# A change to a kernel

A Trainium2 kernel in raw Bass for eight cores. Each change is traced through the code before it is run; then its result is given, and at the end why.

## The inputs

From the reference program:

~~~python
D_MODEL = 1024
BATCH = 8
SEQ = 2048
DEPTH = 2
CHUNK = 64
PLE_DIM = 256
EPS = 1e-6
HG_HEADS = 4
HG_DK = 128
HG_DV = 128
HG_WIDTH = HG_HEADS * HG_DK
CONV_WIDTH = 512
CONV_K = 31
D_FF = 2816
FFN_CONV_K = 3
COL_Q = HG_WIDTH
COL_F = HG_WIDTH
COL_I = HG_HEADS * HG_DV
COL_OG = HG_HEADS * HG_DV
COL_GLU = 2 * CONV_WIDTH
COL_GATE = 2 * D_MODEL
SPLITS = tuple(int(v) for v in np.cumsum([COL_Q, COL_F, COL_I, COL_OG, COL_GLU, D_MODEL]))
IN_COLS = COL_Q + COL_F + COL_I + COL_OG + COL_GLU + COL_GATE
kernel_name = "hybrid_hgrn2_conformer_convffn_ple"
def setup_inputs(seed: int = 0) -> dict:
    key = jax.random.key(seed)
    ks = iter(jax.random.split(key, 32))
    nrm = lambda shape, scale: jax.random.normal(next(ks), shape, jnp.float32) * scale
    gain = lambda shape: 1.0 + nrm(shape, 0.01)
    return {
        "x": nrm((BATCH, SEQ, D_MODEL), 1.0),
        "p": nrm((DEPTH, BATCH, SEQ, PLE_DIM), 1.0),
        "g_mix": gain((DEPTH, D_MODEL)),
        "w_in": nrm((DEPTH, D_MODEL, IN_COLS), D_MODEL ** -0.5),
        "hg_lb_logits": nrm((DEPTH, HG_WIDTH), 0.5),
        "hg_norm_g": gain((DEPTH, HG_DV)),
        "w_br_a": nrm((DEPTH, HG_HEADS * HG_DV, D_MODEL), (HG_HEADS * HG_DV) ** -0.5),
        "b_glu": nrm((DEPTH, COL_GLU), 0.01),
        "conv_w": nrm((DEPTH, CONV_K, CONV_WIDTH), CONV_K ** -0.5),
        "conv_b": nrm((DEPTH, CONV_WIDTH), 0.01),
        "ln_g": gain((DEPTH, CONV_WIDTH)),
        "ln_b": nrm((DEPTH, CONV_WIDTH), 0.01),
        "w_br_b": nrm((DEPTH, CONV_WIDTH, D_MODEL), CONV_WIDTH ** -0.5),
        "w_out": nrm((DEPTH, D_MODEL, D_MODEL), D_MODEL ** -0.5),
        "g_ffn": gain((DEPTH, D_MODEL)),
        "w_up": nrm((DEPTH, D_MODEL, 2 * D_FF), D_MODEL ** -0.5),
        "ffn_conv_w": nrm((DEPTH, FFN_CONV_K, 2 * D_FF), FFN_CONV_K ** -0.5),
        "ffn_conv_b": nrm((DEPTH, 2 * D_FF), 0.01),
        "w_down": nrm((DEPTH, D_FF, D_MODEL), D_FF ** -0.5),
        "g_ple": gain((DEPTH, D_MODEL)),
        "w_ple_gate": nrm((DEPTH, D_MODEL, D_MODEL), D_MODEL ** -0.5),
        "w_ple_proj": nrm((DEPTH, PLE_DIM, D_MODEL), PLE_DIM ** -0.5),
        "g_final": gain((D_MODEL,)),
    }
~~~

## The kernel

This version passes the check below. Parts that the changes do not touch are left out, as marked.

~~~python
from contextlib import ExitStack
import numpy as np
import concourse.bass as bass
import concourse.mybir as mybir
from concourse.bass_utils import run_bass_kernel_spmd
F32 = mybir.dt.float32
BF16 = mybir.dt.bfloat16
AF = mybir.ActivationFunctionType
ALU = mybir.AluOpType
D = 1024
SEQ = 2048
T = 1024
NHALF = 2
DEPTH = 2
EPS = 1e-6
DFF = 2816
NCOL = 368
C_GMIX, C_GFFN, C_GPLE, C_GFIN, C_HGN, C_BGLU, C_CW, C_CB, C_LNG, C_LNB, C_FW, C_FB, C_LG0, C_LG1 = (
    0, 8, 16, 24, 32, 33, 41, 165, 169, 173, 177, 309, 353, 357)
NCONST = 128 + 128 + 512
ARENA = 77824
NSLOT = 5
class Tl:
    __slots__ = ("ap", "w", "r", "dsem", "dcnt", "name", "dead")
    def __init__(self, ap, name=""):
        self.ap = ap
        self.w = None
        self.r = {}
        self.dsem = None
        self.dcnt = 0
        self.name = name
        self.dead = False
class Bank:
    __slots__ = ("ap", "parts")
    def __init__(self, ap, parts):
        self.ap = ap
        self.parts = parts
# ... lines 38 to 44 left out
class Prog:
    ENG = ("pe", "act", "dve", "pool", "sp")
    def __init__(self, nc, es):
        self.nc = nc
        self.es = es
        self.q = {e: [] for e in self.ENG}
        self.cnt = {e: 0 for e in self.ENG}
        self.sem = {e: es.enter_context(nc.semaphore("s_" + e)) for e in self.ENG}
        self.seen = {e: {} for e in self.ENG}
        self.nsem = 0
    def new_sem(self):
        self.nsem += 1
        return self.es.enter_context(self.nc.semaphore("d%d" % self.nsem))
# ... lines 58 to 64 left out
    def _deps(self, eng, reads, writes):
        deps = {}
        def add(k, v):
# ... lines 68 to 82 left out
    def op(self, eng, fn, reads=(), writes=(), inc=True):
        self._wait(eng, self._deps(eng, reads, writes))
        if inc:
            self.cnt[eng] += 1
            c = self.cnt[eng]
            sem = self.sem[eng]
            self.q[eng].append(lambda e, fn=fn, sem=sem: fn(e).then_inc(sem, 1))
        else:
            c = self.cnt[eng] + 1
            self.q[eng].append(fn)
        for t in _flat(reads):
            if t.r.get(eng, 0) < c:
                t.r[eng] = c
        for t in _flat(writes):
            t.w = (eng, c)
            t.r = {}
    def dma(self, eng, fn, out_t=None, in_t=None, sem_t=None):
        reads = [in_t] if in_t is not None else []
        writes = [out_t] if out_t is not None else []
        self._wait(eng, self._deps(eng, reads, writes))
        st = out_t if out_t is not None else sem_t
        if st.dsem is None:
# ... lines 105 to 113 left out
    def run(self, block):
        q = self.q
        @block.tensor
        def _(e):
# ... lines 118 to 120 left out
        def _(e):
# ... lines 122 to 124 left out
        def _(e):
# ... lines 126 to 128 left out
        def _(e):
            for f in q["pool"]:
                f(e)
        @block.sync
        def _(e):
            for f in q["sp"]:
                f(e)
def build_nc(n_layers=DEPTH):
    nc = bass.Bass("TRN2", target_bir_lowering=False)
    dr = {}
    def din(name, shape):
        dr[name] = nc.dram_tensor(name, list(shape), F32, kind="ExternalInput").ap()
        return dr[name]
    xT = din("xT", [D, SEQ])
    pT = din("pT", [DEPTH, 256, SEQ])
    cvec_d = din("cvec", [DEPTH, 128, NCOL])
    const_d = din("consts", [128, NCONST])
    w_in = din("w_in", [DEPTH, D, 5120])
    w_br_a = din("w_br_a", [DEPTH, 512, D])
    w_br_b = din("w_br_b", [DEPTH, 512, D])
    w_out = din("w_out", [DEPTH, D, D])
    w_up = din("w_up", [DEPTH, D, 2 * DFF])
    w_down = din("w_down", [DEPTH, DFF, D])
    w_pg = din("w_ple_gate", [DEPTH, D, D])
    w_pp = din("w_ple_proj", [DEPTH, 256, D])
    outT = nc.dram_tensor("outT", [D, SEQ], F32, kind="ExternalOutput").ap()
    with ExitStack() as es:
        x_sb = es.enter_context(nc.sbuf_tensor("x_sb", [128, 8, SEQ], F32))
        h_sb = es.enter_context(nc.sbuf_tensor("h_sb", [128, 8, T], BF16))
        ws_sb = es.enter_context(nc.sbuf_tensor("ws_sb", [128, NSLOT, 4096], BF16))
        ar = es.enter_context(nc.sbuf_tensor("arena", [128, ARENA // 2], BF16))
        cv_sb = es.enter_context(nc.sbuf_tensor("cv_sb", [128, DEPTH, NCOL], F32))
        ident_sb = es.enter_context(nc.sbuf_tensor("ident", [128, 128], BF16))
        ones_sb = es.enter_context(nc.sbuf_tensor("ones", [128, 128], BF16))
        mask_sb = es.enter_context(nc.sbuf_tensor("mask", [128, 128], F32))
        smask_sb = es.enter_context(nc.sbuf_tensor("smask", [128, 512], F32))
        S32_sb = es.enter_context(nc.sbuf_tensor("S32", [128, 512], F32))
        uhalo_sb = es.enter_context(nc.sbuf_tensor("uhalo", [128, 4, 32], BF16))
# ... lines 167 to 173 stand in the diff
        block = es.enter_context(nc.Block())
        xt = [[[Tl(x_sb[:, kc, hf * T + t_ * 512:hf * T + (t_ + 1) * 512], "x%d_%d_%d" % (kc, hf, t_)) for t_ in range(2)]
               for hf in range(NHALF)] for kc in range(8)]
        xs = [[Bank(x_sb[:, kc, hf * T:(hf + 1) * T], xt[kc][hf]) for hf in range(NHALF)] for kc in range(8)]
        h = [[Tl(h_sb[:, kc, t_ * 512:(t_ + 1) * 512], "h%d_%d" % (kc, t_)) for t_ in range(2)] for kc in range(8)]
        slots = [Tl(ws_sb[:, i, :], "slot%d" % i) for i in range(NSLOT)]
        cv = [Tl(cv_sb[:, l, :], "cv%d" % l) for l in range(DEPTH)]
        ident = Tl(ident_sb[:], "ident")
        ones = Tl(ones_sb[:], "ones")
        mask = Tl(mask_sb[:], "mask")
        smask = Tl(smask_sb[:], "smask")
        S32 = Tl(S32_sb[:], "S32")
        uhalo = Tl(uhalo_sb[:], "uhalo")
        stash = Tl(stash_sb[:], "stash")
        lbt = Tl(lb_sb[:], "lb")
        lbc = Tl(lbc_sb[:], "lbc")
# ... lines 190 to 195 stand in the diff
        bank2 = [Bank(pss[k][:, :], (bank_t[2 * k], bank_t[2 * k + 1])) for k in range(4)]
        ring = {"one": list(range(8)), "two": [0, 1, 2, 3], "i1": 0, "i2": 0}
        def set_banks(one, two):
            ring["one"], ring["two"], ring["i1"], ring["i2"] = list(one), list(two), 0, 0
        def ps():
            t = bank1[ring["one"][ring["i1"] % len(ring["one"])]]
            ring["i1"] += 1
            return t
        def ps2():
            t = bank2[ring["two"][ring["i2"] % len(ring["two"])]]
            ring["i2"] += 1
            return t
        live = []
        def AR(off, nbytes, dtype=BF16, name=""):
            assert off % 4 == 0 and nbytes % 4 == 0 and off + nbytes <= ARENA, (name, off, nbytes)
            v = ar[:, off // 2:(off + nbytes) // 2]
            if dtype == F32:
                v = v.bitcast(F32)
            t = Tl(v, name)
            keep = []
            for (o, e_, old) in live:
                if o < off + nbytes and off < e_:
                    old.dead = True
                    for k, val in old.r.items():
                        if t.r.get(k, 0) < val:
                            t.r[k] = val
                    if old.w:
                        k, val = old.w
                        if t.r.get(k, 0) < val:
                            t.r[k] = val
                else:
                    keep.append((o, e_, old))
            live[:] = keep
            live.append((off, off + nbytes, t))
            return t
        def mm(out_t, out_ap, l_t, l_ap, r_t, r_ap, start, stop, inc):
            P.op("pe", lambda e: e.matmul(out_ap, l_ap, r_ap, start=start, stop=stop),
                 reads=[l_t, r_t], writes=[out_t], inc=inc)
        def act(out_t, out_ap, in_t, in_ap, func, bias=None, scale=None, rd=()):
            kw = {}
            if bias is not None:
                kw["bias"] = bias
            if scale is not None:
                kw["scale"] = scale
            P.op("act", lambda e: e.activation(out=out_ap, in_=in_ap, func=func, **kw),
                 reads=[in_t] + list(rd), writes=[out_t])
        def tt(out_t, out_ap, a_t, a_ap, b_t, b_ap, op, eng="dve"):
            P.op(eng, lambda e: e.tensor_tensor(out=out_ap, in0=a_ap, in1=b_ap, op=op),
                 reads=[a_t, b_t], writes=[out_t])
        def stt(out_t, out_ap, a_t, a_ap, scalar, b_t, b_ap, op0, op1, rd=()):
            P.op("dve", lambda e: e.scalar_tensor_tensor(out=out_ap, in0=a_ap, scalar=scalar, in1=b_ap, op0=op0, op1=op1),
                 reads=[a_t, b_t] + list(rd), writes=[out_t])
        def ts(out_t, out_ap, a_t, a_ap, s1, s2, op0, op1=None, rd=(), eng="dve"):
            if op1 is None:
                P.op(eng, lambda e: e.tensor_scalar(out=out_ap, in0=a_ap, scalar1=s1, scalar2=None, op0=op0),
                     reads=[a_t] + list(rd), writes=[out_t])
            else:
                P.op(eng, lambda e: e.tensor_scalar(out=out_ap, in0=a_ap, scalar1=s1, scalar2=s2, op0=op0, op1=op1),
                     reads=[a_t] + list(rd), writes=[out_t])
        def cp(out_t, out_ap, in_t, in_ap, eng="dve"):
            P.op(eng, lambda e: e.tensor_copy(out=out_ap, in_=in_ap), reads=[in_t], writes=[out_t])
        def mset(t, ap, val, eng="dve"):
            P.op(eng, lambda e: e.memset(ap, val), writes=[t])
# ... lines 259 to 274 left out
        def wrel(i):
            assert i == wstate["released"] + 1, (i, wstate)
            wstate["released"] = i
            w_emit_upto(i + NSLOT)
# ... lines 279 to 296 left out
        def plan_pass(l, stages):
            W = {}
# ... lines 299 to 330 left out
        def load_x(hf, t_):
            c0 = hf * T + t_ * 512
# ... lines 333 to 351 left out
        def lb_ap(l, hd):
            return lbs.ap[:, l, 1, hd:hd + 1], lbs.ap[:, l, 0, hd:hd + 1], lbs
        NSCR = 65536
        def norm_steps(l, hf, gcol, dst, act_only):
            nsq = [AR(NSCR + i * 1024, 1024, BF16, "nsq%d" % i) for i in range(8)]
            nrs = [AR(NSCR + 8192 + i * 2048, 2048, F32, "nrs%d" % i) for i in range(2)]
            ss = [None, None]
            def squares(t_):
                for kc in range(8):
                    xk = xt[kc][hf][t_]
                    if act_only or kc % 2 == 0:
                        act(nsq[kc], nsq[kc].ap, xk, xk.ap, AF.Square)
                    else:
                        tt(nsq[kc], nsq[kc].ap, xk, xk.ap, xk, xk.ap, ALU.mult)
            def sums(t_):
                ss[t_] = ps()
                for kc in range(8):
                    mm(ss[t_], ss[t_].ap, ones, ones.ap, nsq[kc], nsq[kc].ap, kc == 0, kc == 7, True)
            def root(t_):
                act(nrs[t_], nrs[t_].ap, ss[t_], ss[t_].ap, AF.Ln, bias=EPS, scale=1.0 / D)
                act(nrs[t_], nrs[t_].ap, nrs[t_], nrs[t_].ap, AF.Exp, scale=-0.5)
            def scaled(t_, k0):
                for kc in range(k0, k0 + 4):
                    stt(dst[kc][t_], dst[kc][t_].ap, xt[kc][hf][t_], xt[kc][hf][t_].ap, cv[l].ap[:, gcol + kc:gcol + kc + 1],
                        nrs[t_], nrs[t_].ap, ALU.mult, ALU.mult, rd=[cv[l]])
            squares(0)
            yield
            sums(0)
            squares(1)
            yield
            sums(1)
            root(0)
            root(1)
            yield
            scaled(0, 0)
            yield
            scaled(0, 4)
            yield
            scaled(1, 0)
            yield
            scaled(1, 4)
            yield
        def weave(main, side):
            for _ in main:
                if side is not None:
                    next(side, None)
            if side is not None:
                for _ in side:
                    pass
        def kview(st, k, ncol):
# ... lines 402 to 425 stand in the diff
            wfv, wqv = kview(wf, 8, 512), kview(wq, 8, 512)
            wv, wg = wtile(W["v"]), wtile(W["og"])
# ... lines 428 to 600 stand in the diff
                ucb, sqb = ucb2[t_], sqb2[t_]
                for cc in range(4):
                    cp(ucb[cc], ucb[cc].ap, uc32[cc], uc32[cc].ap[:, sl])
                    act(sqb[cc], sqb[cc].ap, uc32[cc], uc32[cc].ap[:, sl], AF.Square)
                p1 = bank1[6 - 2 * t_]
                for cc in range(4):
                    mm(p1, p1.ap, ones, ones.ap, ucb[cc], ucb[cc].ap, cc == 0, cc == 3, cc == 3)
                p2 = bank1[7 - 2 * t_]
                for cc in range(4):
                    mm(p2, p2.ap, ones, ones.ap, sqb[cc], sqb[cc].ap, cc == 0, cc == 3, cc == 3)
                lnp.append((p1, p2))
            for t_ in range(2):
                sl = slice(t_ * 512, (t_ + 1) * 512)
                p1, p2 = lnp[t_]
                mt, vt = mt2[t_], vt2[t_]
                act(mt, mt.ap, p1, p1.ap, AF.Identity, scale=1.0 / 512)
                tt(vt, vt.ap, mt, mt.ap, mt, mt.ap, ALU.mult)
                stt(vt, vt.ap, p2, p2.ap, 1.0 / 512, vt, vt.ap, ALU.mult, ALU.subtract)
                act(vt, vt.ap, vt, vt.ap, AF.Ln, bias=EPS)
                act(vt, vt.ap, vt, vt.ap, AF.Exp, scale=-0.5)
                for cc in range(4):
                    tt(uc32[cc], uc32[cc].ap[:, sl], uc32[cc], uc32[cc].ap[:, sl], mt, mt.ap, ALU.subtract)
# ... lines 623 to 628 stand in the diff
                wga, wgb, wbr = wtile(W["ga%d" % ob]), wtile(W["gb%d" % ob]), wtile(W["br%d" % ob])
                gav, gbv = kview(wga, 8, 512), kview(wgb, 8, 512)
                brav = wbr.ap[:, 0:2048].rearrange("p (k n) -> p k n", k=4)
                brbv = wbr.ap[:, 2048:4096].rearrange("p (k n) -> p k n", k=4)
                for oi in range(4):
                    oc = ob * 4 + oi
                    os_ = slice(oi * 128, (oi + 1) * 128)
                    sa, sb_, t1, t2 = gt[oi % 2]
                    pA, pC = ps2(), ps2()
                    for t_ in range(2):
                        sl = slice(t_ * 512, (t_ + 1) * 512)
                        for kc in range(8):
                            mm(pA, pA.ap[:, sl], wga, gav[:, kc, os_], h[kc][t_], h[kc][t_].ap, kc == 0, kc == 7, kc == 7)
# ... lines 642 to 648 stand in the diff
                    for t_ in range(2):
                        sl = slice(t_ * 512, (t_ + 1) * 512)
                        for kc in range(8):
                            mm(pB, pB.ap[:, sl], wgb, gbv[:, kc, os_], h[kc][t_], h[kc][t_].ap, kc == 0, kc == 7, kc == 7)
                    for t_ in range(2):
                        sl = slice(t_ * 512, (t_ + 1) * 512)
                        for kc in range(4):
                            mm(pD, pD.ap[:, sl], wbr, brbv[:, kc, os_], ucs[kc], ucs[kc].ap[:, sl], kc == 0, kc == 3, kc == 3)
                    act(sb_, sb_.ap, pB, pB.ap, AF.Sigmoid)
                    tt(t2, t2.ap, sb_, sb_.ap, pD, pD.ap, ALU.mult)
                    tt(y[oc], y[oc].ap, t1, t1.ap, t2, t2.ap, ALU.add)
                wrel(W["ga%d" % ob])
                wrel(W["gb%d" % ob])
                wrel(W["br%d" % ob])
            set_banks((6, 7), (0, 1, 2))
            for ob in range(2):
                wo = wtile(W["wo%d" % ob])
                wov = kview(wo, 8, 512)
                for oi in range(4):
                    oc = ob * 4 + oi
                    po = ps2()
                    for t_ in range(2):
                        sl = slice(t_ * 512, (t_ + 1) * 512)
                        for kc in range(8):
                            mm(po, po.ap[:, sl], wo, wov[:, kc, oi * 128:(oi + 1) * 128], y[kc], y[kc].ap[:, sl], kc == 0, kc == 7, kc == 7)
                    tt(xs[oc][hf], xs[oc][hf].ap, po, po.ap, xs[oc][hf], xs[oc][hf].ap, ALU.add)
                    yield
                wrel(W["wo%d" % ob])
        def ple_in(l, hf):
            pbt = AR(45056 + hf * 4096, 4096, BF16, "pb%d" % hf)
            pbv = pbt.ap.rearrange("p (k n) -> p k n", k=2)
            P.dma("pool", lambda e: e.dma_start(out=pbv, in_=pT[l, :, hf * T:(hf + 1) * T].rearrange("(k p) n -> p k n", p=128)), out_t=pbt)
            return pbt, pbv
        def ffn(l, hf, W, pb):
            cvl = cv[l]
            set_banks(range(8), range(4))
            actT = [AR(j * 2048, 2048, BF16, "act%d" % j) for j in range(22)]
            ZW = 1028
            Zg = [AR(45056 + i * ZW * 2, ZW * 2, BF16, "Zg%d" % i) for i in range(2)]
            Zv = [AR(45056 + (2 + i) * ZW * 2, ZW * 2, BF16, "Zv%d" % i) for i in range(2)]
            Zgh = [Tl(z.ap[:, 0:2], "Zgh") for z in Zg]
            Zvh = [Tl(z.ap[:, 0:2], "Zvh") for z in Zv]
            a1 = [[AR(53280 + (p_ * 2 + gv) * 4096, 4096, F32, "a1_%d%d" % (p_, gv)) for gv in range(2)] for p_ in range(2)]
            sgt = [AR(69664 + i * 2048, 2048, BF16, "fsg%d" % i) for i in range(2)]
            def ffn_finish(j):
                par = j % 2
                sg = sgt[par]
# ... lines 696 to 699 left out
            for g in range(6):
# ... lines 701 to 703 left out
                wgv, wvv = kview(wg_, 8, nco), kview(wv_, 8, nco)
                for ji in range(nj):
# ... lines 706 to 710 left out
                    for (gv, z, zh, wt_, wvw, jj) in ((0, zg, zgh, wg_, wgv, j), (1, zv, zvh, wv_, wvv, 22 + j)):
# ... lines 712 to 717 left out
                        pz = ps2()
                        for t_ in range(2):
                            sl = slice(t_ * 512, (t_ + 1) * 512)
# ... lines 721 to 723 left out
                        act(ac, ac.ap, pz, pz.ap, AF.Identity, bias=cvl.ap[:, C_FB + jj:C_FB + jj + 1],
                            scale=cvl.ap[:, wc + 2:wc + 3], rd=[cvl])
# ... lines 726 to 745 left out
            for cb in range(4):
# ... lines 747 to 749 left out
                for oi in range(2):
                    oc = cb * 2 + oi
                    os_ = slice(oi * 128, (oi + 1) * 128)
                    pd = ps2()
                    for t_ in range(2):
                        sl = slice(t_ * 512, (t_ + 1) * 512)
# ... lines 756 to 762 left out
        def alt_h():
            tiles = [[None, None] for _ in range(8)]
# ... lines 765 to 768 left out
        def ple(l, hf, W, h, pbt, pbv):
# ... lines 770 to 772 left out
            for ob in range(2):
                wg_, wp_ = wtile(W["pg%d" % ob]), wtile(W["pp%d" % ob])
                wgv, wpv = kview(wg_, 8, 512), kview(wp_, 2, 512)
                for oi in range(4):
                    oc = ob * 4 + oi
                    os_ = slice(oi * 128, (oi + 1) * 128)
                    sg, tp = sg2[oi % 2], tp2[oi % 2]
                    pg = ps2()
                    for t_ in range(2):
                        sl = slice(t_ * 512, (t_ + 1) * 512)
# ... lines 783 to 785 left out
                    for t_ in range(2):
                        sl = slice(t_ * 512, (t_ + 1) * 512)
# ... lines 788 to 796 left out
        def final_steps(hf):
# ... lines 798 to 815 left out
            for t_ in range(2):
                for kc in range(8):
# ... lines 818 to 822 left out
                    P.dma("sp", lambda e, o=o, dst=dst: e.dma_start(out=dst, in_=o.ap), in_t=o, sem_t=o)
# ... lines 824 to 826 left out
        for _ in norm_steps(0, 0, C_GMIX, h, False):
            pass
        P._wait("sp", {"act": P.cnt["act"]})
# ... lines 830 to 846 left out
        for _ in final_steps(1):
            pass
        P._wait("sp", {t.dsem: t.dcnt for t in out_tiles})
# ... lines 850 to 876 left out
    sm = np.ones((128, 512), np.float32)
# ... lines 878 to 904 left out
~~~

## The check

Each version is built for the chip and then run in the instruction-level simulator with its race detector on. The run must end, and the outputs must be finite and agree with the reference within bounds. A version can fail by a data race, a semaphore race, a deadlock, NaN or inf, wrong values, a read of memory that it has not written, or a refusal by the build. The simulator fills memory that was never written with NaN and refuses most reads of bytes that still belong to an earlier tile.

## Change 1, to the kernel above

~~~diff
--- before.py
+++ after.py
@@ -167,7 +167,7 @@
         stash_sb = es.enter_context(nc.sbuf_tensor("stash", [128, 44, 2], BF16))
         lb_sb = es.enter_context(nc.sbuf_tensor("lb", [128, 4, 4], F32))
         lbc_sb = es.enter_context(nc.sbuf_tensor("lbc", [128, 2, 4], F32))
-        hsm_sb = es.enter_context(nc.sbuf_tensor("hsm", [128, 3, 32], F32))
+        hsm_sb = es.enter_context(nc.sbuf_tensor("hsm", [128, 4, 32], F32))
         lbs_sb = es.enter_context(nc.sbuf_tensor("lbs", [128, 2, 2, 4], F32))
         pss = [es.enter_context(nc.psum_tensor("ps%d" % i, [128, 1024], F32)) for i in range(4)]
         P = Prog(nc, es)
@@ -190,6 +190,7 @@
         elc = Tl(hsm_sb[:, 0, :], "elc")
         emc = Tl(hsm_sb[:, 1, :], "emc")
         mm_ = Tl(hsm_sb[:, 2, :], "m")
+        fac = Tl(hsm_sb[:, 3, :], "fac")
         lbs = Tl(lbs_sb[:], "lbs")
         bank_t = [Tl(pss[i // 2][:, (i % 2) * 512:(i % 2 + 1) * 512], "bank%d" % i) for i in range(8)]
         bank1 = [Bank(t.ap, (t,)) for t in bank_t]
@@ -402,24 +403,28 @@
             return st.ap[:, 0:k * ncol].rearrange("p (k n) -> p k n", k=k)
         def mixer(l, hf, W):
             cvl = cv[l]
-            og_all = AR(0, 8192, BF16, "og")
-            ogv = og_all.ap.rearrange("p (h t) -> p h t", h=4)
             set_banks(range(8), range(4))
-            QT = [AR(16384 + hd * 2048, 2048, BF16, "QT%d" % hd) for hd in range(4)]
-            KT = [AR(24576 + hd * 2048, 2048, BF16, "KT%d" % hd) for hd in range(4)]
-            Vtok = [AR(32768 + j * 1024, 1024, BF16, "V%d" % j) for j in range(8)]
-            sogX = AR(40960, 8192, BF16, "sogX")
-            sogv = sogX.ap.rearrange("p (c h t) -> p c h t", c=8, h=4)
-            Ktok = [AR(49152 + i * 1024, 1024, BF16, "Ktok%d" % i) for i in range(2)]
-            Sb2 = [AR(51200 + i * 1024, 1024, BF16, "Sb%d" % i) for i in range(2)]
-            smT = [AR(53248 + i * 1024, 1024, BF16, "smT%d" % i) for i in range(2)]
-            Sp32 = AR(55296, 2048, F32, "Sp32")
+            sog = [AR(c * 1024, 1024, BF16, "sog%d" % c) for c in range(8)]
+            sogv = ar[:, 0:4096].rearrange("p (c h t) -> p c h t", c=8, h=4)
+            CB = 16384
+            QT = [AR(CB + c * 3072, 1024, BF16, "QT%d" % c) for c in range(8)]
+            KT = [AR(CB + c * 3072 + 1024, 1024, BF16, "KT%d" % c) for c in range(8)]
+            Vtok = [AR(CB + c * 3072 + 2048, 1024, BF16, "V%d" % c) for c in range(8)]
+            qkv = ar[:, CB // 2:CB // 2 + 12288].rearrange("p (c x h t) -> p c x h t", c=8, x=3, h=4)
+            Ktok = [AR(40960 + i * 1024, 1024, BF16, "Ktok%d" % i) for i in range(2)]
+            Sb2 = [AR(43008 + i * 1024, 1024, BF16, "Sb%d" % i) for i in range(2)]
+            smT = [AR(45056 + i * 1024, 1024, BF16, "smT%d" % i) for i in range(2)]
+            Sp = [S32, AR(47104, 2048, F32, "Sp1")]
+            osq_ = [AR(49152 + i * 1024, 1024, BF16, "osq%d" % i) for i in range(2)]
+            osd = AR(51200, 2048, F32, "osd")
+            ot_ = [AR(53248 + i * 2048, 2048, F32, "ot%d" % i) for i in range(2)]
             for i in range(2):
                 mset(smT[i], smT[i].ap.rearrange("p (h v) -> p h v", h=4)[64:128, :, 0:64], 0.0)
             tmp = [[AR(57344 + (s * 5 + i) * 2048, 2048, F32, "tmp%d_%d" % (s, i)) for i in range(5)] for s in range(2)]
             elc3 = elc.ap.rearrange("p (h c) -> p h c", h=4)
             emc3 = emc.ap.rearrange("p (h c) -> p h c", h=4)
             m3 = mm_.ap.rearrange("p (h c) -> p h c", h=4)
+            fac3 = fac.ap.rearrange("p (h c) -> p h c", h=4)
             if hf == 0:
                 mset(S32, S32.ap, 0.0)
             wf, wq = wtile(W["f"]), wtile(W["q"])
@@ -428,173 +433,195 @@
             wvv, wgv = kview(wv, 8, 512), kview(wg, 8, 512)
             def gate_ph1(hd, t_):
                 lb_a, oml_a, lb_t = lb_ap(l, hd)
-                A, G, B, C, Fq = tmp[(hd * 2 + t_) % 2]
+                A, G, B, C, Fq = tmp[hd % 2]
+                cs = slice(t_ * 4, (t_ + 1) * 4)
                 pf = ps()
                 for kc in range(8):
                     mm(pf, pf.ap, wf, wfv[:, kc, hd * 128:(hd + 1) * 128], h[kc][t_], h[kc][t_].ap, kc == 0, kc == 7, kc == 7)
                 pq = ps()
                 for kc in range(8):
                     mm(pq, pq.ap, wq, wqv[:, kc, hd * 128:(hd + 1) * 128], h[kc][t_], h[kc][t_].ap, kc == 0, kc == 7, kc == 7)
-                j = hd * 2 + t_
+                j = t_ * 4 + hd
+                pv = ps()
+                for kc in range(8):
+                    mm(pv, pv.ap, h[kc][t_], h[kc][t_].ap[:, hd * 128:(hd + 1) * 128], wv, wvv[:, kc, :], kc == 0, kc == 7, kc == 7)
                 pz = ps()
                 for kc in range(8):
                     mm(pz, pz.ap, wg, wgv[:, kc, hd * 128:(hd + 1) * 128], h[kc][t_], h[kc][t_].ap, kc == 0, kc == 7, kc == 7)
-                pv = ps()
-                for kc in range(8):
-                    mm(pv, pv.ap, h[kc][j // 4], h[kc][j // 4].ap[:, (j % 4) * 128:(j % 4 + 1) * 128], wv, wvv[:, kc, :], kc == 0, kc == 7, kc == 7)
                 act(A, A.ap, pf, pf.ap, AF.Tanh, scale=0.5)
                 act(Fq, Fq.ap, pq, pq.ap, AF.Silu)
-                act(sogX, sogv[:, t_ * 4:(t_ + 1) * 4, hd, :], pz, pz.ap.rearrange("p (c t) -> p c t", c=4), AF.Silu)
+                act(Bank(None, sog[cs]), sogv[:, cs, hd, :], pz, pz.ap.rearrange("p (c t) -> p c t", c=4), AF.Silu)
                 ts(A, A.ap, A, A.ap, oml_a, lb_a, ALU.mult, ALU.add, rd=[lb_t])
                 cp(Vtok[j], Vtok[j].ap, pv, pv.ap)
                 ts(G, G.ap, A, A.ap, -1.0, 1.0, ALU.mult, ALU.add)
             def gate_ph2(hd, t_):
-                sl = slice(t_ * 512, (t_ + 1) * 512)
-                A, G, B, C, Fq = tmp[(hd * 2 + t_) % 2]
+                A, G, B, C, Fq = tmp[hd % 2]
+                cs = slice(t_ * 4, (t_ + 1) * 4)
+                four = lambda t: t.ap.rearrange("p (c t) -> p c t", c=4)
                 act(B, B.ap, A, A.ap, AF.Ln)
                 P.op("dve", lambda e, C=C, B=B: e.tensor_tensor_scan(out=C.ap, data0=smask.ap, data1=B.ap, initial=0.0,
                                                                      op0=ALU.mult, op1=ALU.add),
                      reads=[smask, B], writes=[C])
-                c0 = t_ * 4
-                cp(mm_, m3[:, hd, c0:c0 + 4], C, C.ap[:, 63::128])
-                act(emc, emc3[:, hd, c0:c0 + 4], mm_, m3[:, hd, c0:c0 + 4], AF.Exp)
-                C3 = C.ap.rearrange("p (c t) -> p c t", c=4)
-                tt(C, C3, C, C3, mm_, m3[:, hd, c0:c0 + 4].unsqueeze(2).to_broadcast([128, 4, 128]), ALU.subtract)
+                cp(mm_, m3[:, hd, cs], C, C.ap[:, 63::128])
+                act(emc, emc3[:, hd, cs], mm_, m3[:, hd, cs], AF.Exp)
+                tt(C, four(C), C, four(C), mm_, m3[:, hd, cs].unsqueeze(2).to_broadcast([128, 4, 128]), ALU.subtract)
                 act(B, B.ap, C, C.ap, AF.Exp)
                 act(A, A.ap, C, C.ap, AF.Exp, scale=-1.0)
-                cp(elc, elc3[:, hd, c0:c0 + 4], B, B.ap[:, 127::128])
-                tt(QT[hd], QT[hd].ap[:, sl], Fq, Fq.ap, B, B.ap, ALU.mult)
-                tt(KT[hd], KT[hd].ap[:, sl], G, G.ap, A, A.ap, ALU.mult)
-            for hd in range(4):
-                gate_ph1(hd, 0)
-                gate_ph1(hd, 1)
-                gate_ph2(hd, 0)
-                gate_ph2(hd, 1)
+                cp(elc, elc3[:, hd, cs], B, B.ap[:, 127::128])
+                tt(Bank(None, QT[cs]), qkv[:, cs, 0, hd, :], Fq, four(Fq), B, four(B), ALU.mult)
+                tt(Bank(None, KT[cs]), qkv[:, cs, 1, hd, :], G, four(G), A, four(A), ALU.mult)
+            for t_ in range(2):
+                for hp_ in range(2):
+                    gate_ph1(2 * hp_, t_)
+                    gate_ph1(2 * hp_ + 1, t_)
+                    gate_ph2(2 * hp_, t_)
+                    gate_ph2(2 * hp_ + 1, t_)
+            tt(fac, fac3[:, :, 0:7], elc, elc3[:, :, 0:7], emc, emc3[:, :, 1:8], ALU.mult)
             wrel(W["f"])
             wrel(W["q"])
             wrel(W["v"])
             wrel(W["og"])
             UW = 1056
-            u = [AR(67584 + cc * UW * 2, UW * 2, BF16, "u%d" % cc) for cc in range(4)]
+            u = [AR(57344 + cc * UW * 2, UW * 2, BF16, "u%d" % cc) for cc in range(4)]
             sgt = [AR(8192 + i * 2048, 2048, F32, "sgt%d" % i) for i in range(2)]
             wa, wb = wtile(W["glua"]), wtile(W["glub"])
             wav, wbv = kview(wa, 8, 512), kview(wb, 8, 512)
-            for cc in range(4):
-                if hf == 0:
-                    mset(u[cc], u[cc].ap[:, 0:30], 0.0)
-                else:
-                    cp(u[cc], u[cc].ap[:, 0:30], uhalo, uhalo.ap[:, cc, 0:30])
-                for t_ in range(2):
-                    sl = slice(t_ * 512, (t_ + 1) * 512)
-                    pa = ps()
-                    for kc in range(8):
-                        mm(pa, pa.ap, wa, wav[:, kc, cc * 128:(cc + 1) * 128], h[kc][t_], h[kc][t_].ap, kc == 0, kc == 7, kc == 7)
-                    pg = ps()
-                    for kc in range(8):
-                        mm(pg, pg.ap, wb, wbv[:, kc, cc * 128:(cc + 1) * 128], h[kc][t_], h[kc][t_].ap, kc == 0, kc == 7, kc == 7)
-                    sg = sgt[(cc * 2 + t_) % 2]
-                    act(sg, sg.ap, pg, pg.ap, AF.Sigmoid, bias=cvl.ap[:, C_BGLU + 4 + cc:C_BGLU + 5 + cc], rd=[cvl])
-                    stt(u[cc], u[cc].ap[:, 30 + t_ * 512:30 + (t_ + 1) * 512], pa, pa.ap, cvl.ap[:, C_BGLU + cc:C_BGLU + cc + 1],
-                        sg, sg.ap, ALU.add, ALU.mult, rd=[cvl])
-                if hf == 0:
-                    cp(uhalo, uhalo.ap[:, cc, 0:30], u[cc], u[cc].ap[:, T:T + 30])
-            wrel(W["glua"])
-            wrel(W["glub"])
-            osq_ = [AR(57344 + i * 5120, 1024, BF16, "osq%d" % i) for i in range(2)]
-            osd_ = [AR(57344 + i * 5120 + 1024, 2048, F32, "osd%d" % i) for i in range(2)]
-            ot32_ = [AR(57344 + i * 5120 + 3072, 2048, F32, "ot32%d" % i) for i in range(2)]
-            pb = bank1
-            p_o = [pb[0], pb[1]]
-            p_scs = [pb[2], pb[3]]
-            p_kvs = [pb[4], pb[5]]
-            p_ss, p_tr = pb[6], pb[7]
+            uc32 = [None] * 4
+            def dg_tiles(off):
+                whole = AR(off, 7936, BF16, "dg")
+                out = [Tl(whole.ap[:, k * 128:(k + 1) * 128], "dgt%d" % k) for k in range(31)]
+                for t in out:
+                    t.r = dict(whole.r)
+                return whole, out
+            def build_dg(tiles, cc):
+                for k in range(31):
+                    ts(tiles[k], tiles[k].ap, ident, ident.ap, cvl.ap[:, C_CW + cc * 31 + k:C_CW + cc * 31 + k + 1], None, ALU.mult, rd=[cvl])
+            def fill_steps():
+                set_banks((5, 6, 7), ())
+                dg = [dg_tiles(65792), None]
+                build_dg(dg[0][1], 0)
+                for cc in range(4):
+                    if hf == 0:
+                        mset(u[cc], u[cc].ap[:, 0:30], 0.0)
+                    else:
+                        cp(u[cc], u[cc].ap[:, 0:30], uhalo, uhalo.ap[:, cc, 0:30])
+                    for t_ in range(2):
+                        pg = ps()
+                        for kc in range(8):
+                            mm(pg, pg.ap, wb, wbv[:, kc, cc * 128:(cc + 1) * 128], h[kc][t_], h[kc][t_].ap, kc == 0, kc == 7, kc == 7)
+                        sg = sgt[(cc * 2 + t_) % 2]
+                        act(sg, sg.ap, pg, pg.ap, AF.Sigmoid, bias=cvl.ap[:, C_BGLU + 4 + cc:C_BGLU + 5 + cc], rd=[cvl])
+                        yield
+                        pa = ps()
+                        for kc in range(8):
+                            mm(pa, pa.ap, wa, wav[:, kc, cc * 128:(cc + 1) * 128], h[kc][t_], h[kc][t_].ap, kc == 0, kc == 7, kc == 7)
+                        stt(u[cc], u[cc].ap[:, 30 + t_ * 512:30 + (t_ + 1) * 512], pa, pa.ap, cvl.ap[:, C_BGLU + cc:C_BGLU + cc + 1],
+                            sg, sg.ap, ALU.add, ALU.mult, rd=[cvl])
+                        yield
+                    if hf == 0:
+                        cp(uhalo, uhalo.ap[:, cc, 0:30], u[cc], u[cc].ap[:, T:T + 30])
+                wrel(W["glua"])
+                wrel(W["glub"])
+                dg[1] = dg_tiles(8192)
+                build_dg(dg[1][1], 1)
+                for cc in range(4):
+                    for t_ in range(2):
+                        sl = slice(t_ * 512, (t_ + 1) * 512)
+                        pc = ps()
+                        for k in range(31):
+                            tk = dg[cc % 2][1][k]
+                            mm(pc, pc.ap, tk, tk.ap, u[cc], u[cc].ap[:, t_ * 512 + k:t_ * 512 + k + 512], k == 0, k == 30, k == 30)
+                            if k % 8 == 7:
+                                yield
+                        if uc32[cc] is None:
+                            uc32[cc] = AR(CB + cc * 4096, 4096, F32, "uc32_%d" % cc)
+                        act(uc32[cc], uc32[cc].ap[:, sl], pc, pc.ap, AF.Identity, bias=cvl.ap[:, C_CB + cc:C_CB + cc + 1], rd=[cvl])
+                        yield
+                    if cc + 2 < 4:
+                        build_dg(dg[cc % 2][1], cc + 2)
+                for whole, tiles in dg:
+                    for tk in tiles:
+                        for kk, val in list(tk.r.items()) + ([tk.w] if tk.w else []):
+                            if whole.r.get(kk, 0) < val:
+                                whole.r[kk] = val
+            p_tr, p_sc, p_kv, p_o, p_ss = bank1[0:5]
             p_trb = p_tr.ap.bitcast(BF16)
-            S3v = S32.ap.rearrange("p (h v) -> p h v", h=4)
-            Sp3v = Sp32.ap.rearrange("p (h v) -> p h v", h=4)
-            def hg_pre(c):
-                cs = slice(c * 128, (c + 1) * 128)
-                kt, sm, p_sc, p_kv = Ktok[c % 2], smT[c % 2], p_scs[c % 2], p_kvs[c % 2]
-                for hd in range(4):
-                    P.op("pe", lambda e, hd=hd, cs=cs: e.transpose(p_trb[:, hd * 128:(hd + 1) * 128], KT[hd].ap[:, cs], ident.ap),
-                         reads=[KT[hd], ident], writes=[p_tr], inc=(hd == 3))
-                act(kt, kt.ap, p_tr, p_trb[:, 0:512], AF.Copy)
-                for hd in range(4):
-                    b0 = hd * 128
-                    t0_ = c * 128
-                    mm(p_sc, p_sc.ap[:, b0 + 64:b0 + 128], KT[hd], KT[hd].ap[:, cs], QT[hd], QT[hd].ap[:, t0_ + 64:t0_ + 128],
-                       True, True, False)
-                    mm(p_sc, p_sc.ap[0:64, b0:b0 + 64], KT[hd], KT[hd].ap[:, t0_:t0_ + 64], QT[hd], QT[hd].ap[:, t0_:t0_ + 64],
-                       True, True, hd == 3)
-                sm3 = sm.ap.rearrange("p (h v) -> p h v", h=4)
-                sc3 = p_sc.ap.rearrange("p (h v) -> p h v", h=4)
-                tt(sm, sm3[:, :, 64:128], p_sc, sc3[:, :, 64:128],
-                   mask, mask.ap[:, 64:128].unsqueeze(1).to_broadcast([128, 4, 64]), ALU.mult)
-                tt(sm, sm3[0:64, :, 0:64], p_sc, sc3[0:64, :, 0:64],
-                   mask, mask.ap[0:64, 0:64].unsqueeze(1).to_broadcast([64, 4, 64]), ALU.mult)
-                for hd in range(4):
-                    hs = slice(hd * 128, (hd + 1) * 128)
-                    mm(p_kv, p_kv.ap[:, hs], kt, kt.ap[:, hs], Vtok[c], Vtok[c].ap[:, hs], True, True, hd == 3)
-            def hg_rec(c):
-                cs = slice(c * 128, (c + 1) * 128)
-                sm, p_kv, po, Sb = smT[c % 2], p_kvs[c % 2], p_o[c % 2], Sb2[c % 2]
-                tt(Sp32, Sp3v, S32, S3v, emc, emc3[:, :, c:c + 1].to_broadcast([128, 4, 128]), ALU.mult)
-                act(Sb, Sb.ap, Sp32, Sp32.ap, AF.Copy)
-                tt(S32, S32.ap, p_kv, p_kv.ap, Sp32, Sp32.ap, ALU.add)
-                tt(S32, S3v, S32, S3v, elc, elc3[:, :, c:c + 1].to_broadcast([128, 4, 128]), ALU.mult)
-                for hd in range(4):
-                    hs = slice(hd * 128, (hd + 1) * 128)
-                    mm(po, po.ap[:, hs], Vtok[c], Vtok[c].ap[:, hs], sm, sm.ap[:, hs], True, False, False)
-                    mm(po, po.ap[:, hs], Sb, Sb.ap[:, hs], QT[hd], QT[hd].ap[:, cs], False, True, hd == 3)
-                osq, osd, ot32 = osq_[c % 2], osd_[c % 2], ot32_[c % 2]
-                act(osq, osq.ap, po, po.ap, AF.Square)
-                mm(p_ss, p_ss.ap, ones, ones.ap, osq, osq.ap, True, True, True)
-                act(osd, osd.ap, p_ss, p_ss.ap, AF.Ln, bias=EPS, scale=1.0 / 128)
-                act(osd, osd.ap, osd, osd.ap, AF.Exp, scale=-0.5)
-            def hg_post(c):
-                cs = slice(c * 128, (c + 1) * 128)
-                po, osd, ot32 = p_o[c % 2], osd_[c % 2], ot32_[c % 2]
-                stt(ot32, ot32.ap, po, po.ap, cvl.ap[:, C_HGN:C_HGN + 1], osd, osd.ap, ALU.mult, ALU.mult, rd=[cvl])
-                tt(og_all, ogv[:, :, cs], ot32, ot32.ap.rearrange("p (h t) -> p h t", h=4), sogX, sogv[:, c, :, :], ALU.mult)
-            hg_pre(0)
-            for c in range(8):
-                if c + 1 < 8:
-                    hg_pre(c + 1)
-                hg_rec(c)
-                if c >= 1:
-                    hg_post(c - 1)
-            hg_post(7)
-            dg = [AR(24832 + i * 7936, 7936, BF16, "dg%d" % i) for i in range(2)]
-            uc32 = [AR(40704 + cc * 4096, 4096, F32, "uc32_%d" % cc) for cc in range(4)]
-            dgt = [[Tl(dg[i].ap[:, k * 128:(k + 1) * 128], "dgt%d_%d" % (i, k)) for k in range(31)] for i in range(2)]
-            for i in range(2):
-                for k in range(31):
-                    dgt[i][k].r = dict(dg[i].r)
-            def build_dg(cc):
-                for k in range(31):
-                    tk = dgt[cc % 2][k]
-                    ts(tk, tk.ap, ident, ident.ap, cvl.ap[:, C_CW + cc * 31 + k:C_CW + cc * 31 + k + 1], None, ALU.mult, rd=[cvl])
-            build_dg(0)
-            build_dg(1)
-            for cc in range(4):
-                for t_ in range(2):
-                    sl = slice(t_ * 512, (t_ + 1) * 512)
-                    pc = ps()
-                    for k in range(31):
-                        tk = dgt[cc % 2][k]
-                        mm(pc, pc.ap, tk, tk.ap, u[cc], u[cc].ap[:, t_ * 512 + k:t_ * 512 + k + 512], k == 0, k == 30, k == 30)
-                    act(uc32[cc], uc32[cc].ap[:, sl], pc, pc.ap, AF.Identity, bias=cvl.ap[:, C_CB + cc:C_CB + cc + 1], rd=[cvl])
-                if cc + 2 < 4:
-                    build_dg(cc + 2)
-            for i in range(2):
-                for tk in dgt[i]:
-                    for kk, val in list(tk.r.items()) + ([tk.w] if tk.w else []):
-                        if dg[i].r.get(kk, 0) < val:
-                            dg[i].r[kk] = val
+            def rec_steps():
+                h3 = lambda ap: ap.rearrange("p (h v) -> p h v", h=4)
+                def keys(c):
+                    kt = Ktok[c % 2]
+                    for hd in range(4):
+                        hs = slice(hd * 128, (hd + 1) * 128)
+                        P.op("pe", lambda e, hs=hs: e.transpose(p_trb[:, hs], KT[c].ap[:, hs], ident.ap),
+                             reads=[KT[c], ident], writes=[p_tr], inc=(hd == 3))
+                    act(kt, kt.ap, p_tr, p_trb[:, 0:512], AF.Copy)
+                    for hd in range(4):
+                        b0 = hd * 128
+                        mm(p_sc, p_sc.ap[:, b0 + 64:b0 + 128], KT[c], KT[c].ap[:, b0:b0 + 128], QT[c], QT[c].ap[:, b0 + 64:b0 + 128],
+                           True, True, False)
+                        mm(p_sc, p_sc.ap[0:64, b0:b0 + 64], KT[c], KT[c].ap[:, b0:b0 + 64], QT[c], QT[c].ap[:, b0:b0 + 64],
+                           True, True, hd == 3)
+                    sm, sm3, sc3 = smT[c % 2], h3(smT[c % 2].ap), h3(p_sc.ap)
+                    tt(sm, sm3[:, :, 64:128], p_sc, sc3[:, :, 64:128],
+                       mask, mask.ap[:, 64:128].unsqueeze(1).to_broadcast([128, 4, 64]), ALU.mult)
+                    tt(sm, sm3[0:64, :, 0:64], p_sc, sc3[0:64, :, 0:64],
+                       mask, mask.ap[0:64, 0:64].unsqueeze(1).to_broadcast([64, 4, 64]), ALU.mult)
+                def outer(c):
+                    kt = Ktok[c % 2]
+                    for hd in range(4):
+                        hs = slice(hd * 128, (hd + 1) * 128)
+                        mm(p_kv, p_kv.ap[:, hs], kt, kt.ap[:, hs], Vtok[c], Vtok[c].ap[:, hs], True, True, hd == 3)
+                    a_, b_ = Sp[c % 2], Sp[(c + 1) % 2]
+                    tt(b_, b_.ap, p_kv, p_kv.ap, a_, a_.ap, ALU.add)
+                    fc = (fac, fac3[:, :, c:c + 1]) if c < 7 else (elc, elc3[:, :, 7:8])
+                    tt(b_, h3(b_.ap), b_, h3(b_.ap), fc[0], fc[1].to_broadcast([128, 4, 128]), ALU.mult)
+                    if c < 7:
+                        act(Sb2[(c + 1) % 2], Sb2[(c + 1) % 2].ap, b_, b_.ap, AF.Copy)
+                def rows(c):
+                    Sb, sm = Sb2[c % 2], smT[c % 2]
+                    for hd in range(4):
+                        hs = slice(hd * 128, (hd + 1) * 128)
+                        mm(p_o, p_o.ap[:, hs], Vtok[c], Vtok[c].ap[:, hs], sm, sm.ap[:, hs], True, False, False)
+                        mm(p_o, p_o.ap[:, hs], Sb, Sb.ap[:, hs], QT[c], QT[c].ap[:, hs], False, True, hd == 3)
+                    act(osq_[c % 2], osq_[c % 2].ap, p_o, p_o.ap, AF.Square)
+                    stt(ot_[c % 2], ot_[c % 2].ap, p_o, p_o.ap, cvl.ap[:, C_HGN:C_HGN + 1], sog[c], sog[c].ap, ALU.mult, ALU.mult, rd=[cvl])
+                def scale(c):
+                    mm(p_ss, p_ss.ap, ones, ones.ap, osq_[c % 2], osq_[c % 2].ap, True, True, True)
+                    act(osd, osd.ap, p_ss, p_ss.ap, AF.Ln, bias=EPS, scale=1.0 / 128)
+                    act(osd, osd.ap, osd, osd.ap, AF.Exp, scale=-0.5)
+                    tt(sog[c], sog[c].ap, ot_[c % 2], ot_[c % 2].ap, osd, osd.ap, ALU.mult)
+                tt(S32, h3(S32.ap), S32, h3(S32.ap), emc, emc3[:, :, 0:1].to_broadcast([128, 4, 128]), ALU.mult)
+                act(Sb2[0], Sb2[0].ap, S32, S32.ap, AF.Copy)
+                keys(0)
+                yield
+                outer(0)
+                yield
+                for c in range(8):
+                    if c + 1 < 8:
+                        keys(c + 1)
+                    yield
+                    rows(c)
+                    yield
+                    if c + 1 < 8:
+                        outer(c + 1)
+                    yield
+                    scale(c)
+                    yield
+            rec = rec_steps()
+            n_side = 34
+            n_main = 48
+            done = 0
+            for i, _ in enumerate(fill_steps()):
+                while done * n_main < (i + 1) * n_side:
+                    next(rec, None)
+                    done += 1
+            for _ in rec:
+                pass
             ucs = [AR(8192 + cc * 2048, 2048, BF16, "ucs%d" % cc) for cc in range(4)]
-            ucb2 = [[AR(57088 + t_ * 8192 + cc * 1024, 1024, BF16, "ucb%d_%d" % (t_, cc)) for cc in range(4)] for t_ in range(2)]
-            sqb2 = [[AR(61184 + t_ * 8192 + cc * 1024, 1024, BF16, "sqb%d_%d" % (t_, cc)) for cc in range(4)] for t_ in range(2)]
-            mt2 = [AR(16384 + t_ * 4096, 2048, F32, "mt%d" % t_) for t_ in range(2)]
-            vt2 = [AR(18432 + t_ * 4096, 2048, F32, "vt%d" % t_) for t_ in range(2)]
+            ucb2 = [[AR(57344 + t_ * 8192 + cc * 1024, 1024, BF16, "ucb%d_%d" % (t_, cc)) for cc in range(4)] for t_ in range(2)]
+            sqb2 = [[AR(61440 + t_ * 8192 + cc * 1024, 1024, BF16, "sqb%d_%d" % (t_, cc)) for cc in range(4)] for t_ in range(2)]
+            mt2 = [AR(40960 + t_ * 4096, 2048, F32, "mt%d" % t_) for t_ in range(2)]
+            vt2 = [AR(43008 + t_ * 4096, 2048, F32, "vt%d" % t_) for t_ in range(2)]
             lnp = []
             for t_ in range(2):
                 sl = slice(t_ * 512, (t_ + 1) * 512)
@@ -623,6 +650,7 @@
                     tt(uc32[cc], uc32[cc].ap[:, sl], uc32[cc], uc32[cc].ap[:, sl], vt, vt.ap, ALU.mult)
                     act(ucs[cc], ucs[cc].ap[:, sl], uc32[cc], uc32[cc].ap[:, sl], AF.Silu,
                         bias=cvl.ap[:, C_LNB + cc:C_LNB + cc + 1], scale=cvl.ap[:, C_LNG + cc:C_LNG + cc + 1], rd=[cvl])
+            set_banks(range(8), range(4))
             y = [AR(16384 + oc * 2048, 2048, BF16, "y%d" % oc) for oc in range(8)]
             gt = [[AR(32768 + (s * 4 + i) * 4096, 4096, F32, "gt%d_%d" % (s, i)) for i in range(4)] for s in range(2)]
             for ob in range(2):
@@ -642,7 +670,8 @@
                     for t_ in range(2):
                         sl = slice(t_ * 512, (t_ + 1) * 512)
                         for kc in range(4):
-                            mm(pC, pC.ap[:, sl], wbr, brav[:, kc, os_], og_all, ogv[:, kc, sl], kc == 0, kc == 3, kc == 3)
+                            mm(pC, pC.ap[:, sl], wbr, brav[:, kc, os_], Bank(None, sog[t_ * 4:(t_ + 1) * 4]), sogv[:, t_ * 4:(t_ + 1) * 4, kc, :],
+                               kc == 0, kc == 3, kc == 3)
                     act(sa, sa.ap, pA, pA.ap, AF.Sigmoid)
                     tt(t1, t1.ap, sa, sa.ap, pC, pC.ap, ALU.mult)
                     pB, pD = ps2(), ps2()
~~~

### Trace

1. The hunks, in order.
- Hunk 1: `hsm_sb` grows from 3 to 4 rows, 128 bytes more per partition.
- Hunk 2: new tile `fac` on row 3 of `hsm_sb`.
- Hunk 3: new arena map with per-chunk `sog`, `QT`, `KT`, `Vtok`, plus `Sp`, `osq_`, `osd`, `ot_`; view `fac3`.
- Hunk 4: gate loops reordered; `fac` computed; GLU and convolution become `fill_steps` on banks 5 to 7; the recurrence becomes `rec_steps` on banks 0 to 4; the two are interleaved 48 to 34; `u`, `dg`, `uc32`, `ucb2`, `sqb2`, `mt2`, `vt2` move.
- Hunk 5: `set_banks(range(8), range(4))` restored.
- Hunk 6: the `pC` matmul reads `sogv` in place of `ogv`.

2. SBUF total in bytes per partition: x 65536, h 16384, ws 40960, arena 77824, cv 2944, ident 256, ones 256, mask 512, smask 2048, S32 2048, uhalo 256, stash 176, lb 64, lbc 32, hsm 512, lbs 64. The sum is 209872. The Trainium skill, page "SBUF — State Buffer", gives about 208 KiB usable, 212992 bytes, so about 3 KiB remains.

3. Arena map. `sog` 0–8192; `sgt` 8192–12288; chunks 16384–40960 (12288 bf16 elements, as in `qkv`); `Ktok` to 43008; `Sb2` to 45056; `smT` to 47104; `Sp1` to 49152; `osq_` to 51200; `osd` to 53248; `ot_` to 57344; `tmp` 57344–77824. After the gates, `u` takes 57344–65792 and `dg[0]` 65792–73728. `dg[1]` takes 8192–16128 after the last read of `sgt` is emitted, and `t.r = dict(whole.r)` hands the old readers to each slice. No two live tiles overlap here.

4. Gate indices. With `t_`=0, `hd`=0, `j`=0 and tokens 0–127; with `t_`=1, `hd`=3, `j`=7 and columns 384–511 of `h[kc][1]`. `tmp[hd % 2]` alternates across the pair ph1, ph1, ph2, ph2, so neither set is rewritten before its ph2. All four heads of each chunk of `QT`, `KT` and `sog` are written before `rec_steps` starts. `fac3[:, :, 0:7]` is written after all eight columns of `elc` and `emc`; column 7 of `fac` is never read, since `c < 7` selects it.

5. Does `uc32` overwrite chunks that the recurrence still needs? Rec steps are numbered: 1 `keys(0)`, 2 `outer(0)`, then 3+4c `keys(c+1)`, 4+4c `rows(c)`, 5+4c `outer(c+1)`, 6+4c `scale(c)`, 34 in all. Fill yields number 16 + 8×4 = 48. After yield i, `done` is ceil((i+1)·34/48).
- `uc32[0]`, 16384–20480, covers chunk 0 and `QT[1]`. It is made after i=18, `done`=14; `rows(1)` is step 8.
- `uc32[1]`, 20480–24576, reaches `KT[2]`. i=26, `done`=20; `rows(2)` is step 12.
- `uc32[2]`, 24576–28672, ends with chunk 3. i=34, `done`=25; `rows(3)` is step 16.
- `uc32[3]`, 28672–32768, reaches `QT[5]`. i=42, `done`=31; `rows(5)` is step 24.
Each allocation follows the last reader, and `AR` copies `old.r` and `old.w` into the new tile, which orders the write.

6. The state arithmetic. The old code formed S' = S·emc[c], then S = (kv + S')·elc[c]. The new code keeps S' directly: `S32` is scaled by emc[0], and `outer(c)` multiplies by fac[c] = elc[c]·emc[c+1]. `outer(0)` reads `S32` and writes `Sp1`; `outer(3)` reads `Sp1` and writes `S32`; `outer(7)` reads `Sp1` and writes `S32` scaled by elc[7], the state the next half expects. `outer(c+1)` rewrites `Sb2[c % 2]` one step after `rows(c)` reads it. `keys(c+1)` rewrites the `smT` and `Ktok` last read by `rows(c-1)` and `outer(c-1)`. The product p_o·gain·sog·osd equals the old one.

7. Open accumulation groups. The convolution yields at k=7, 15, 23 with its group open in bank 5, 6 or 7, while `start=True` matmuls and transposes hit banks 0 to 4. The Trainium skill, page "PSUM — Partial Sum Buffer", states that a first matmul clears the bits of its own bank only, so the open sum survives. The non-incrementing matmuls record `cnt + 1`, which a later PE increment meets, and `pc.w` is set afresh at `k == 30` before the evacuating `act` reads it.

8. The readers of `p_o`, bank 3. `rows(c)` ends with two lines:
`act(osq_[c % 2], osq_[c % 2].ap, p_o, p_o.ap, AF.Square)` on ScalarE, and
`stt(ot_[c % 2], ot_[c % 2].ap, p_o, p_o.ap, ..., sog[c], sog[c].ap, ...)` on VectorE.
Both read all 128 partitions and 512 columns. Is one ordered after the other? In the old code the `stt` took `osd` as its second input, and `osd` came from Square, then the `p_ss` matmul, then Ln and Exp. That chain put the VectorE read after the ScalarE read, and it is removed.
For c=0 the `stt` reads `p_o` (writer PE, the `hd == 3` increment), `sog[0]` (writer ScalarE, in the gate phase) and `cvl`; it writes `ot_[0]`. For c=4 and c=7 the earlier reader of `ot_` is VectorE itself in `scale`. The latest ScalarE count VectorE can have waited on comes from `osd` of the previous chunk or from a fill step emitted before `rows(c)`, all below this Square. The Square in turn precedes the `stt` and has no dependency on it. In `op`, a read only records `t.r[eng]`, and `Tl` has no field marking PSUM. The body of `_deps`, lines 68 to 82, is left out.
So both instructions are released by the same PE increment. The same PSUM page states that two engines on one bank and quadrant collide even when both only read, ScalarE against VectorE included. This is an unordered bank conflict, first at `rows(0)` of layer 0, half 0.

9. The other recurrence banks. `p_tr` and `p_ss` are read by ScalarE alone, `p_sc` and `p_kv` by VectorE alone, and the next PE write to each depends on the recorded reader. In the GLU, `pg` and `pa` come from successive `ps()` calls and sit in different banks. Each `tt` and `stt` takes at most one PSUM input.

10. After the weave. The generator runs to its end, so the slice readers are merged into `whole.r` before `ucs` takes 8192–16384 and `ucb2[1]`, `sqb2[1]` take 65536–73728. `mt2` and `vt2` tile 40960–49152, clear of `uc32`. Hunk 5 refills the empty `two` ring before `ps2()` is called.

11. Hunk 6. The moving operand is [128, 4, 128] with 512 elements per partition, chunk then token, matching `pC.ap[:, sl]`; its partitions come from dim 0. The Trainium skill does not say whether the builder wants equal ranks for output and moving operand; the element counts agree. `sog[c]` holds the final value after `scale(c)`, and the read depends on all four parts.

12. Weighing. Space, aliasing, indices and arithmetic close on printed lines. The one fault found is the pair of unordered reads of bank 3 in `rows`, present on every chunk and whatever the schedule. The forecast is that the race detector reports a PSUM bank conflict between the ScalarE Square and the VectorE `stt` on `p_o` at `rows(0)`.

Verdict before the run: it fails with a data race (chance of passing: 36 in 100).

### Result

The version failed with a data race.

~~~text
PsumBankConflict: PSUM bank conflict (core 0): DVE READ(ps1) and the earlier Activation READ(ps1) both use PSUM bank 3, partitions 0-31, and nothing orders them: the earlier instruction is Activation instruction #78 and engine DVE is only synchronized with Activation instructions through #75.
Prior Instruction I-12041 : ACT Activation out=[dt.bfloat16@arena_set+24576:[[38912, 128], [1, 512]]] in=[dt.float32@ps1_set+512:[[1024, 128], [1, 512]], 0, 1, 0] func=ActivationFunctionType.Square  update:S[s_act]++1
Current Instruction I-15002 : DVE TensorScalarPtr out=[dt.float32@arena_set+13312:[[19456, 128], [1, 512]]] in=[dt.float32@ps1_set+512:[[1024, 128], [1, 512]], dt.float32@cv_sb_set+32:[[736, 128], [1, 1]], dt.bfloat16@arena_set:[[38912, 128], [1, 512]]] op0=AluOpType.mult reverse0=False op1=AluOpType.mult reverse1=False apply_transpose=False is_tensor_scalar_addr=False is_scalar_tensor_tensor=True is_tensor_tensor_scan=False negate_second_output=False  update:S[s_dve]++1
~~~

## Trying a fix

Step 8 found this fault. In the message, Activation #78 is the Square of `p_o`, bank 3. The DVE TensorScalarPtr is the `stt` in `rows`, synchronized only through #75. The `stt` must wait for that Square, and reading its `osq_` tile supplies the dependency.

~~~diff
--- before.py
+++ after.py
@@ -585,5 +585,6 @@
                         mm(p_o, p_o.ap[:, hs], Sb, Sb.ap[:, hs], QT[c], QT[c].ap[:, hs], False, True, hd == 3)
                     act(osq_[c % 2], osq_[c % 2].ap, p_o, p_o.ap, AF.Square)
-                    stt(ot_[c % 2], ot_[c % 2].ap, p_o, p_o.ap, cvl.ap[:, C_HGN:C_HGN + 1], sog[c], sog[c].ap, ALU.mult, ALU.mult, rd=[cvl])
+                    stt(ot_[c % 2], ot_[c % 2].ap, p_o, p_o.ap, cvl.ap[:, C_HGN:C_HGN + 1], sog[c], sog[c].ap, ALU.mult, ALU.mult,
+                        rd=[cvl, osq_[c % 2]])
                 def scale(c):
                     mm(p_ss, p_ss.ap, ones, ones.ap, osq_[c % 2], osq_[c % 2].ap, True, True, True)
~~~

Listing `osq_[c % 2]` as a read makes VectorE wait for the Square's completion on every chunk, so bank 3 has one reader at a time. The Square needs no later VectorE result, so no cycle arises; the next Square into that tile also waits for a `stt` two chunks back, emitted long before. Space and values stay unchanged. The remaining risk is a fault later in the run, which the first error hid. Chance of passing: 86 in 100.

The patched version passed the check.

The pass confirms that waiting for the Square closes the reported race and that the check finds no further fault in the version, which was not run on a chip. The patch cures the fault: each `stt` follows its Square. That a listed read waits for the tile's writer rests on the left-out body of `_deps`; the pass bears it out. The reverse order, with `ot_[c % 2]` in the Square's `rd` and the lines swapped, would be another place; it is untested.

## Why change 1 failed

The deciding rule is in the Trainium skill, page "PSUM — Partial Sum Buffer": two engines on one bank and quadrant collide even when both only read. Before the change, the `stt` of `hg_post` took `osd`, so its wait came with the data. A run of the failing version on the chip could go wrong: by that page, two such reads that overlap raise the collision error and mostly return wrong data (not run).

The trace in hindsight. Step 8 decided it and holds, with the right pair, bank and trip. It rested in part on the left-out body of `_deps`; the message shows that nothing there ordered these two readers. Steps 7 and 9 and the `AR` ordering in steps 3, 5 and 10 rested on the same unseen lines, so step 12 says too much where it has aliasing close on printed lines. Step 11 left open the ranks of the `pC` matmul operands. The patched version keeps all those lines and the larger `hsm_sb`, and the build and the simulator accept them together. The trace named no second fault, and the run showed none.

To carry over. When a change drops or swaps an input of an instruction that reads or writes PSUM, check whether that input carried the only order against another engine's access, reads included, to the same bank and 32-partition quadrant. A tracker that records reads without ordering them does not separate two engines reading one bank.
